# A change to a kernel

A Trainium2 kernel in raw Bass for eight cores. Each change is traced through the code before it is run; then its result is given, and at the end why.

## The inputs

From the reference program:

~~~python
D_MODEL = 1024
BATCH = 2
SEQ = 8192
DEPTH = 1
CHUNK = 64
N_LEFT_CHUNKS = 8
BAND = (N_LEFT_CHUNKS + 1) * CHUNK
MIX_WIDTH = D_MODEL
CONV_WIDTH = MIX_WIDTH // 2
ATTN_WIDTH = MIX_WIDTH - CONV_WIDTH
HEAD_DIM = 64
N_HEADS = ATTN_WIDTH // HEAD_DIM
CONV_KERNEL = 31
MAX_REL = 128
D_FF = 2816
FFN_CONV_KERNEL = 3
IN_COLS = 2 * CONV_WIDTH + 3 * ATTN_WIDTH
EPS = 1e-6
NEG_INF = -1e30
kernel_name = "chunk_causal_conformer_hybrid_block"
def setup_inputs(seed: int = 0) -> dict:
    key = jax.random.key(seed)
    ks = jax.random.split(key, 20)
    L = DEPTH
    nrm = jax.random.normal
    f32 = jnp.float32
    return {
        "x": nrm(ks[0], (BATCH, SEQ, D_MODEL), f32),
        "norm_mix_pre": 1.0 + 0.05 * nrm(ks[1], (L, D_MODEL), f32),
        "w_in": nrm(ks[2], (L, D_MODEL, IN_COLS), f32) * D_MODEL ** -0.5,
        "conv_dw_w": nrm(ks[3], (L, CONV_KERNEL, CONV_WIDTH), f32) * CONV_KERNEL ** -0.5,
        "conv_dw_b": 0.01 * nrm(ks[4], (L, CONV_WIDTH), f32),
        "conv_ln_g": 1.0 + 0.05 * nrm(ks[5], (L, CONV_WIDTH), f32),
        "conv_ln_b": 0.01 * nrm(ks[6], (L, CONV_WIDTH), f32),
        "rel_bias": 0.5 * nrm(ks[7], (L, N_HEADS, 2 * MAX_REL + 1), f32),
        "w_out": nrm(ks[8], (L, MIX_WIDTH, D_MODEL), f32) * MIX_WIDTH ** -0.5,
        "norm_mix_post": 1.0 + 0.05 * nrm(ks[9], (L, D_MODEL), f32),
        "norm_ffn_pre": 1.0 + 0.05 * nrm(ks[10], (L, D_MODEL), f32),
        "w_up": nrm(ks[11], (L, D_MODEL, 2 * D_FF), f32) * D_MODEL ** -0.5,
        "ffn_dw_w": nrm(ks[12], (L, FFN_CONV_KERNEL, 2 * D_FF), f32) * FFN_CONV_KERNEL ** -0.5,
        "ffn_dw_b": 0.01 * nrm(ks[13], (L, 2 * D_FF), f32),
        "w_down": nrm(ks[14], (L, D_FF, D_MODEL), f32) * D_FF ** -0.5,
        "norm_ffn_post": 1.0 + 0.05 * nrm(ks[15], (L, D_MODEL), f32),
    }
~~~

## The kernel

This version passes the check below. Parts that the changes do not touch are left out, as marked.

~~~python
import numpy as np
from contextlib import ExitStack
import concourse.bass as bass
import concourse.mybir as mybir
from concourse.bass_utils import run_bass_kernel_spmd
F32 = mybir.dt.float32
BF16 = mybir.dt.bfloat16
AF = mybir.ActivationFunctionType
ALU = mybir.AluOpType
D = 1024
NT = 21
NQ = 17
QC = NQ * 128
OWN = 2048
DFF = 2816
EPS = 1e-6
NB = 53200
GR = 128
FINE, FINE_END = 9216, 12288
NH = 260
NO = 257
class Sched:
    def __init__(self, nc, es):
        self.nc = nc
        self.es = es
        self.eng = {"pe": nc.tensor, "act": nc.scalar, "dve": nc.vector,
                    "pool": nc.gpsimd, "sp": nc.sync}
        self.sem = {e: es.enter_context(nc.semaphore("s_" + e)) for e in self.eng}
# ... lines 29 to 31 left out
        self.rd = {}
# ... lines 33 to 47 left out
        row = 16384 if name == "ps" else NB * 4
        off = (int(ap.offset) * esz) % row
        free = sorted([(s * esz, n) for s, n in dims[1:] if n > 1 and s != 0], reverse=True)
        runs = []
        def walk(o, d):
            span = sum(s * (n - 1) for s, n in d) + esz
            full = esz
            for s, n in d:
                full *= n
            if not d or full * 2 >= span or span <= 2 * GR:
                runs.append((o, o + span))
                return
            s, n = d[0]
            for i in range(n):
                walk(o + i * s, d[1:])
# ... lines 63 to 74 left out
    def _need(self, e, tok, out):
        if tok is None:
            return
        sem, name, val, peng = tok
        if peng == "pe" and e == "pe":
            return
        if self.known[e].get(name, 0) >= val:
            return
        cur = out.get(name)
        if cur is None or cur[2] < val:
            out[name] = tok
    def _emit_waits(self, e, need):
        kn = self.known[e]
        for name, tok in need.items():
            if kn.get(name, 0) >= tok[2]:
                continue
            self.eng[e].wait_ge(tok[0], tok[2])
            kn[name] = tok[2]
            for n, v in self.snap.get((name, tok[2]), {}).items():
                if kn.get(n, 0) < v:
                    kn[n] = v
# ... lines 96 to 110 left out
    def _record(self, tok, rc, wc):
        for c in rc:
            r = self.rd.get(c)
            if r is None:
                r = self.rd[c] = {}
            cur = r.get(tok[1])
            if cur is None or cur[2] < tok[2]:
                r[tok[1]] = tok
        for c in wc:
            self.wr[c] = tok
            self.rd[c] = {}
    def _cl(self, aps):
        out = []
        for a in aps:
            out += self.cells(a)
        return out
    def op(self, e, fn, reads=(), writes=()):
        rc, wc = self._cl(reads), self._cl(writes)
        self._deps(e, rc, wc)
        ins = fn(self.eng[e])
        self.cnt[e] += 1
        ins.then_inc(self.sem[e], 1)
        tok = (self.sem[e], "s_" + e, self.cnt[e], e)
        self.snap[(tok[1], tok[2])] = dict(self.known[e])
        self._record(tok, rc, wc)
        self.ninst[e] += 1
    def mm(self, fn, reads=(), writes=(), last=True):
        e = "pe"
        rc, wc = self._cl(reads), self._cl(writes)
        self._deps(e, rc, wc)
        ins = fn(self.eng[e])
        self.ninst[e] += 1
        tok = (self.sem[e], "s_pe", self.cnt[e] + 1, e)
        if last:
            self.cnt[e] += 1
            ins.then_inc(self.sem[e], 1)
            self.snap[(tok[1], tok[2])] = dict(self.known[e])
        self._record(tok, rc, wc)
    def dma(self, q, slot, fn, reads=(), writes=()):
        if slot not in self.dsem:
            self.dsem[slot] = [self.es.enter_context(self.nc.semaphore("d_" + slot)), 0]
        rc, wc = self._cl(reads), self._cl(writes)
        self._deps(q, rc, wc, self.dlast.get(slot))
        ins = fn(self.eng[q])
        ds = self.dsem[slot]
        ins.then_inc(ds[0], 16)
        ds[1] += 16
        tok = (ds[0], "d_" + slot, ds[1], None)
        self.dlast[slot] = tok
        self.snap[(tok[1], tok[2])] = dict(self.known[q])
        self._record(tok, rc, wc)
def cat(*lists):
    out = []
    for l in lists:
        out += list(l)
    return out
def build_program():
    nc = bass.Bass("TRN2", target_bir_lowering=False)
    dr = lambda name, shape, dt=F32, kind="ExternalInput": nc.dram_tensor(name, shape, dt, kind=kind).ap()
# ... lines 170 to 184 left out
    h1s = nc.dram_tensor("h1s", [OWN, D], F32).ap()
    scr1 = nc.dram_tensor("scr1", [4, 128, 8, NH], BF16).ap()
    scr2 = nc.dram_tensor("scr2", [4, 8, 128, 288], BF16).ap()
    with ExitStack() as es:
        S = Sched(nc, es)
        big = es.enter_context(nc.sbuf_tensor("big", [128, NB], F32))
        PS = es.enter_context(nc.psum_tensor("ps", [128, 8, 512], F32))
        def view(off, shape, dt):
            n = int(np.prod(shape))
            nb = n * (4 if dt == F32 else 2)
            assert off % 4 == 0 and nb % 4 == 0 and off + nb <= NB * 4, (off, nb)
            ap = big[:, off // 4:(off + nb) // 4]
            if dt != F32:
                ap = ap.bitcast(dt)
            if len(shape) == 2:
                ap = ap.rearrange("p (a b) -> p a b", a=shape[0])
            elif len(shape) == 3:
                ap = ap.rearrange("p (a b c) -> p a b c", a=shape[0], b=shape[1])
            return ap
        ident_f = view(0, [128], F32)
        ident_b = view(512, [128], BF16)
        smat = view(768, [128], BF16)
        gbA = view(1024, [1024], F32)
# ... lines 208 to 211 left out
        nh1 = view(10308, [1], F32)
        rden = view(10312, [8], F32)
        stat = view(10344, [448], F32)
        stat_i = [0]
        def newstat():
            i = stat_i[0]
            stat_i[0] += 1
            assert stat_i[0] <= 448
            return stat[:, i:i + 1]
        E = view(12288, [8, 1024], BF16)
        kT = view(28672, [4, 13 * 128], BF16)
        V1 = view(41984, [13, 8, 65], BF16)
        qT = [view(55552 + i * 4096, [4, 512], BF16) for i in range(2)]
        qh = view(63744, [4, 32], BF16)
        pT_ring = [view(64000 + i * 2048, [2, 512], BF16) for i in range(3)]
        attn_tok = view(70144, [4, 512], BF16)
        T = [view(64000 + i * 10240, [40, 16, 8], BF16) for i in range(2)]
        hin = view(84480, [4, 8, NH], BF16)
        cs = view(74240, [32, NO], BF16)
        attn_outT = view(90752, [4, QC], BF16)
        conv_outT = view(108160, [4, QC], BF16)
        hglu = view(108160, [4, 8, NH], BF16)
        cf = view(108160, [32, NO], F32)
        stage = view(125568, [4, 8, NO], BF16)
        mvr = [view(142080 + i * 1152, [NO], F32) for i in range(2)]
        cb_ring = [view(144384 + i * 1152, [2, NO], BF16) for i in range(3)]
        csq_ring = [view(147840 + i * 1152, [2, NO], BF16) for i in range(3)]
        etmp = [view(143360 + i * 2560, [640], F32) for i in range(3)]
        uT = {2: view(124800, [8, 512], BF16), 1: view(132992, [8, 128], BF16), 0: view(135040, [8, 512], BF16)}
        for i in range(3):
            uT[3 + i] = view(176256 + i * 8192, [8, 512], BF16)
        W_qkv = view(151680, [8, 1536], BF16)
        wsh = view(200832, [160, 8], BF16)
        mexp = view(203392, [16, 8], BF16)
        W_glu = view(12288, [8, 1024], BF16)
        xring = [view(28672 + i * 4096, [1024], F32) for i in range(4)]
# ... lines 248 to 258 left out
        NRING, PF = 8, 6
# ... lines 260 to 266 left out
        w_in_v = w_in_d.rearrange("(k p) c -> p k c", p=128)
        slot_of = lambda w: 12 if w == 0 else (w - 1) % 12
        psb = lambda b: PS[:, b, :]
        psb16 = lambda b: PS[:, b, :].bitcast(BF16)
        ring_i = [0]
        def nbank(n=6):
            i = ring_i[0] % n
            ring_i[0] += 1
            return i
        def rstd_from(ssq, out, n_feat):
            tmp = newstat()
            S.op("pool", lambda e: e.tensor_scalar(out=tmp, in0=ssq, scalar1=1.0 / n_feat, scalar2=EPS, op0=ALU.mult, op1=ALU.add),
                 [ssq], [tmp])
            S.op("pool", lambda e: e.tensor_tensor(out=out, in0=tmp, in1=nh1, op=ALU.pow), [tmp, nh1], [out])
# ... lines 281 to 284 left out
        def x_dma(w):
            i = pos[w] % 4
            S.dma("sp", "xt%d" % i, lambda e: e.dma_start(out=xring[i], in_=xw[w * 128:(w + 1) * 128, :]), [], [xring[i]])
        def s1a(w):
            i = pos[w] % 4
            xt, ub = xring[i], ubr[i]
            ssq, r = newstat(), newstat()
            S.op("act", lambda e: e.activation(out=junk1, in_=xt, func=AF.Square, accum_out=ssq), [xt], [junk1, ssq])
            rstd_from(ssq, r, D)
            S.op("dve", lambda e: e.scalar_tensor_tensor(out=ub, in0=xt, scalar=r, in1=gbA, op0=ALU.mult, op1=ALU.mult),
                 [xt, r, gbA], [ub])
        def s1b(w):
            ub = ubr[pos[w] % 4]
            pt = psb16(6 + pos[w] % 2)
            for k in range(8):
                S.mm(lambda e, k=k: e.transpose(out=pt[:, k * 128:(k + 1) * 128], in_=ub[:, k * 128:(k + 1) * 128], identity=ident_b),
                     [ub[:, k * 128:(k + 1) * 128], ident_b], [pt], last=(k == 7))
        def s1c(w):
            pt = psb16(6 + pos[w] % 2)
            g = grp_of(w)
            j = w - g0_of[g]
            dst = uT[g][:, :, j * 128:(j + 1) * 128]
            S.op("act", lambda e: e.copy(out=dst, in_=pt.rearrange("p (k t) -> p k t", k=8)), [pt], [dst])
        for w in order[:4]:
            x_dma(w)
        S.dma("act", "c_g0", lambda e: e.dma_start(out=gbA, in_=gvec_d[0:1, :].partition_broadcast(128)), [], [gbA])
        S.dma("act", "c_id", lambda e: e.dma_start(out=ident_f, in_=ident_d), [], [ident_f])
        S.op("pool", lambda e: e.memset(nh1, -0.5), [], [nh1])
        for k in range(8):
            S.dma("pool", "wg%d" % k, lambda e, k=k: e.dma_start(out=W_glu[:, k, :], in_=w_in_v[:, k, 0:1024]), [], [W_glu[:, k, :]])
        S.op("dve", lambda e: e.tensor_copy(out=ident_b, in_=ident_f), [ident_f], [ident_b])
        for w in order[:4]:
            s1a(w)
        for w in order[4:8]:
            x_dma(w)
        S.dma("act", "c_flag", lambda e: e.dma_start(out=flag, in_=flag_d), [], [flag])
        S.dma("act", "c_cvt", lambda e: e.dma_start(out=cvt, in_=cvt_d.rearrange("p (a b) -> p a b", a=3)), [], [cvt])
        S.dma("act", "c_fdw", lambda e: e.dma_start(out=fdw, in_=fdw_d.rearrange("p (a b) -> p a b", a=44)), [], [fdw])
        for w in order[:4]:
            s1b(w)
            s1c(w)
        for w in order[4:6]:
            s1a(w)
        nxt = [8, 6, 4, 4]
        def adv_dma():
            if nxt[0] < len(order):
                x_dma(order[nxt[0]])
                nxt[0] += 1
        def adv_a():
            if nxt[1] < len(order):
                s1a(order[nxt[1]])
                nxt[1] += 1
        def hookfn(lim):
            def f():
                if nxt[2] < lim:
                    w = order[nxt[2]]
                    nxt[2] += 1
                    s1b(w)
                    s1c(w)
                    adv_a()
                    adv_dma()
            return f
        def glu(g, hook, first=False):
            lo = 96 if g == 1 else 0
            N = 32 if g == 1 else 512
            n0 = 0 if g == 1 else 4 + 64 * (g - 2)
            nn = N // 8
            rhs = lambda k: uT[g][:, k, lo:lo + N]
            def fin(c, bg, bv):
                sg = sigr[c % 2][:, :N]
                S.op("act", lambda e: e.activation(out=sg, in_=psb(bg)[:, :N], func=AF.Sigmoid), [psb(bg)], [sg])
                dst = hglu[:, c, :, n0:n0 + nn]
                S.op("dve", lambda e: e.tensor_tensor(out=dst.rearrange("p s n -> p n s"), in0=psb(bv)[:, :N].rearrange("p (n s) -> p n s", s=8),
                                                      in1=sg.rearrange("p (n s) -> p n s", s=8), op=ALU.mult), [psb(bv), sg], [dst])
            def blk(col, b, ks):
                for k in ks:
                    S.mm(lambda e, k=k: e.matmul(psb(b)[:, :N], lhsT=W_glu[:, k, col:col + 128], rhs=rhs(k), start=(k == 0), stop=(k == 7)),
                         [W_glu[:, k, col:col + 128], rhs(k)], [psb(b)], last=(k == 7))
            cols = [((4 + c) * 128, c * 128) for c in range(4)]
            if first:
                banks = [nbank() for _ in range(6)]
                for k in range(8):
                    for j in range(6):
                        blk(cols[j // 2][j % 2], banks[j], [k])
                for c in range(3):
                    fin(c, banks[2 * c], banks[2 * c + 1])
                    hook()
                cs_ = [3]
            else:
                cs_ = [0, 1, 2, 3]
            for c in cs_:
                bg, bv = nbank(), nbank()
                blk(cols[c][0], bg, range(8))
                if g != 1:
                    hook()
                blk(cols[c][1], bv, range(8))
                fin(c, bg, bv)
                if c % 2 == 0 or g == 1:
                    hook()
                if g == 5:
                    S.dma("sp", "hst%d" % c, lambda e, c=c: e.dma_start(out=scr1[c], in_=hglu[:, c, :, :]), [hglu[:, c, :, :]], [("scr1", c)])
                    S.dma("sp", "hld%d" % c, lambda e, c=c: e.dma_start(
                        out=hin[:, c, :, :], in_=scr1[c].rearrange("(b c) s n -> (c s) b n", c=16)), [("scr1", c)], [hin[:, c, :, :]])
        def build_T(cc):
            dst = T[cc % 2]
            S.op("dve", lambda e: e.tensor_tensor(out=dst, in0=wsh[:, cc * 40:(cc + 1) * 40, :].unsqueeze(2).to_broadcast([128, 40, 16, 8]),
                                                  in1=mexp.unsqueeze(1).to_broadcast([128, 40, 16, 8]), op=ALU.mult), [wsh, mexp], [dst])
        glu(2, hookfn(9), first=True)
        for k in range(8):
            S.dma("pool", "wq%d" % k, lambda e, k=k: e.dma_start(out=W_qkv[:, k, :], in_=w_in_v[:, k, 1024:2560]), [], [W_qkv[:, k, :]])
        S.dma("pool", "c_wsh", lambda e: e.dma_start(out=wsh, in_=wsh_d.rearrange("p (a b) -> p a b", b=8)), [], [wsh])
        S.dma("pool", "c_mexp", lambda e: e.dma_start(out=mexp, in_=mexp_d.rearrange("p (a b) -> p a b", b=8)), [], [mexp])
        S.dma("pool", "c_smat", lambda e: e.dma_start(out=smat, in_=smat_d), [], [smat])
        glu(1, hookfn(9))
        while nxt[2] < 9:
            hookfn(9)()
        glu(3, hookfn(13))
        while nxt[2] < 13:
            hookfn(13)()
        glu(4, hookfn(17))
        while nxt[2] < 17:
            hookfn(17)()
        build_T(0)
        build_T(1)
        glu(5, hookfn(21))
        while nxt[2] < 21:
            hookfn(21)()
        S.op("pool", lambda e: e.memset(V1[:, :, :, 64:65], 1.0), [], [V1])
        for a, b in ((0, 4), (12, 13)):
            S.op("pool", lambda e, a=a, b=b: e.tensor_scalar(out=V1[:, a:b, :, 64:65], in0=V1[:, a:b, :, 64:65], scalar1=flag, scalar2=1e-30,
                                                             op0=ALU.mult, op1=ALU.max), [V1[:, a:b, :, 64:65], flag], [V1[:, a:b, :, 64:65]])
        def build_E(h):
            et = etmp[h % 3]
            S.dma("sp", "et%d" % (h % 3), lambda e: e.dma_start(out=et, in_=biasT_d[h]), [], [et])
            S.op("act", lambda e: e.activation(out=E[:, h, 0:640], in_=et, func=AF.Exp), [et], [E[:, h, 0:640]])
            S.op("pool", lambda e: e.tensor_copy(out=E[:, h, 640:1024], in_=E[:, h, 0:384]), [E[:, h, 0:384]], [E[:, h, 640:1024]])
        flip = [0, True]
        def evac(dst, src, eng=None):
            if eng is None:
                eng = ("dve", "act")[flip[0] % 2] if flip[1] else "dve"
                flip[0] += 1
            if eng == "act":
                S.op("act", lambda e: e.copy(out=dst, in_=src), [src], [dst])
            else:
                S.op("dve", lambda e: e.tensor_copy(out=dst, in_=src), [src], [dst])
        def proj(g, lo, N, col, bank):
            b = bank()
            for k in range(8):
                S.mm(lambda e, k=k: e.matmul(psb(b)[:, :N], lhsT=W_qkv[:, k, col:col + 128], rhs=uT[g][:, k, lo:lo + N], start=(k == 0), stop=(k == 7)),
                     [W_qkv[:, k, col:col + 128], uT[g][:, k, lo:lo + N]], [psb(b)], last=(k == 7))
            return b
        def qkv(g, bank, eng=None):
            nt = 1 if g == 1 else 4
            N = nt * 128
            w0 = g0_of[g]
            for c in range(4):
                b = proj(g, 0, N, 512 + c * 128, bank)
                if g == 0:
                    evac(kT[:, c, 12 * 128:13 * 128], psb(b)[:, 0:128], eng)
                    evac(kT[:, c, 0:384], psb(b)[:, 128:512], eng)
                else:
                    s = slot_of(w0) * 128
                    evac(kT[:, c, s:s + N], psb(b)[:, :N], eng)
                yield
            if g >= 1:
                for c in range(4):
                    if g == 1:
                        b = proj(g, 96, 32, c * 128, bank)
                        evac(qh[:, c, :], psb(b)[:, :32], eng)
                    else:
                        b = proj(g, 0, 512, c * 128, bank)
                        evac(qT[g % 2][:, c, :], psb(b)[:, :], eng)
                    yield
            if g == 4:
                S.op("pool", lambda e: e.memset(V1[:, 0:4, :, 64:65], 1.0), [], [V1[:, 0:4, :, 64:65]])
            for j in range(nt):
                b = bank()
                for k in range(8):
                    S.mm(lambda e, k=k: e.matmul(psb(b), lhsT=uT[g][:, k, j * 128:(j + 1) * 128], rhs=W_qkv[:, k, 1024:1536], start=(k == 0), stop=(k == 7)),
                         [W_qkv[:, k, 1024:1536], uT[g][:, k, j * 128:(j + 1) * 128]], [psb(b)], last=(k == 7))
                evac(V1[:, slot_of(w0 + j), :, 0:64], psb(b).rearrange("p (h d) -> p h d", h=8), eng)
                yield
        hcount = [0]
        for g in (0, 1, 2):
            for _ in qkv(g, nbank):
                hcount[0] += 1
                if hcount[0] % 3 == 0 and hcount[0] // 3 <= 8:
                    build_E(hcount[0] // 3 - 1)
        def conv_stats(u):
            for j in range(2):
                blk = 2 * u + j
                for bank, src in ((6, cb_ring[u % 3]), (7, csq_ring[u % 3])):
                    S.mm(lambda e, bank=bank, src=src, j=j: e.matmul(psb(bank)[:, :NO], lhsT=smat, rhs=src[:, j, :], start=(blk == 0), stop=(blk == 31)),
                         [smat, src[:, j, :]], [psb(bank)], last=(j == 1))
        for u in range(16):
            cc = u // 4
            if u % 4 == 0 and cc >= 2:
                build_T(cc)
            pr = u % 3
            for j in range(2):
                bl = (2 * u + j) % 8
                for m in range(5):
                    S.mm(lambda e, j=j, bl=bl, m=m: e.matmul(
                        PS[:, 2 * pr + j, (m // 4):NO], lhsT=T[cc % 2][:, bl * 5 + m, :, :].rearrange("p c r -> p (c r)"),
                        rhs=hin[:, cc, bl, (3 - m if m < 4 else 0):(3 - m + NO if m < 4 else NO - 1)], start=(m == 0), stop=(m == 4)),
                         [T[cc % 2][:, bl * 5 + m, :, :], hin[:, cc, bl, :]], [psb(2 * pr + j)], last=(j == 1 and m == 4))
            pp = PS[:, 2 * pr:2 * pr + 2, 0:NO]
            c2 = cf[:, 2 * u:2 * u + 2, :]
            S.op("dve", lambda e: e.tensor_tensor(out=c2, in0=pp, in1=cvt[:, 0, 2 * u:2 * u + 2].unsqueeze(2).to_broadcast([128, 2, NO]), op=ALU.add),
                 [pp, cvt], [c2])
            for j in range(2):
                S.op("act", lambda e, j=j: e.activation(out=csq_ring[u % 3][:, j, :], in_=PS[:, 2 * pr + j, 0:NO], func=AF.Square,
                                                        bias=cvt[:, 0, 2 * u + j:2 * u + j + 1]), [psb(2 * pr + j), cvt], [csq_ring[u % 3][:, j, :]])
            S.op("dve", lambda e: e.tensor_copy(out=cb_ring[u % 3], in_=c2), [c2], [cb_ring[u % 3]])
            if u >= 2:
                conv_stats(u - 2)
        conv_stats(14)
        conv_stats(15)
        mean, var = mvr
        S.op("act", lambda e: e.mul(out=mean, in_=psb(6)[:, :NO], mul=1.0 / 512), [psb(6)], [mean])
        S.op("dve", lambda e: e.tensor_tensor(out=var, in0=mean, in1=mean, op=ALU.mult), [mean], [var])
        S.op("dve", lambda e: e.scalar_tensor_tensor(out=var, in0=psb(7)[:, :NO], scalar=1.0 / 512, in1=var, op0=ALU.mult, op1=ALU.subtract),
             [psb(7), var], [var])
        S.op("dve", lambda e: e.tensor_scalar(out=var, in0=var, scalar1=0.0, scalar2=EPS, op0=ALU.max, op1=ALU.add), [var], [var])
        S.op("act", lambda e: e.activation(out=var, in_=var, func=AF.Ln), [var], [var])
        S.op("act", lambda e: e.activation(out=var, in_=var, func=AF.Exp, scale=-0.5), [var], [var])
        rstdv = var
        def center(q):
            z = cf[:, 4 * q:4 * q + 4, :]
            S.op("pool", lambda e: e.tensor_tensor(out=z, in0=z, in1=mean.unsqueeze(1).to_broadcast([128, 4, NO]), op=ALU.subtract), [z, mean], [z])
        def scale(q):
            z = cf[:, 4 * q:4 * q + 4, :]
            S.op("dve", lambda e: e.tensor_tensor(out=z, in0=z, in1=rstdv.unsqueeze(1).to_broadcast([128, 4, NO]), op=ALU.mult), [z, rstdv], [z])
        def silu(cc):
            for b in range(8 * cc, 8 * cc + 8):
                S.op("act", lambda e, b=b: e.activation(out=cs[:, b, :], in_=cf[:, b, :], func=AF.Silu, scale=cvt[:, 1, b:b + 1], bias=cvt[:, 2, b:b + 1]),
                     [cf[:, b, :], cvt], [cs[:, b, :]])
        def cs_store(cc):
            S.dma("sp", "cst%d" % cc, lambda e: e.dma_start(out=scr2[cc].rearrange("b q n -> q b n")[:, :, 0:NO], in_=cs[:, 8 * cc:8 * cc + 8, :]),
                  [cs[:, 8 * cc:8 * cc + 8, :]], [("scr2", cc)])
        def stage_ld(cc):
            S.dma("sp", "cld%d" % cc, lambda e: e.dma_start(out=stage[:, cc, :, :],
                                                            in_=scr2[cc].rearrange("b (c r) n -> (b c) r n", r=8)[:, :, 0:NO]),
                  [("scr2", cc)], [stage[:, cc, :, :]])
        def reorder(cc, g):
            src = stage[:, cc, :, 1 + 64 * g:65 + 64 * g]
            dst = conv_outT[:, cc, 128 + 512 * g:128 + 512 * (g + 1)]
            S.op("pool", lambda e: e.tensor_copy(out=dst.rearrange("p (n r) -> p r n", r=8), in_=src), [src], [dst])
        def reorder_h():
            S.op("pool", lambda e: e.memset(conv_outT[:, :, 0:126], 0.0), [], [conv_outT[:, :, 0:126]])
            S.op("pool", lambda e: e.tensor_copy(out=conv_outT[:, :, 126:128], in_=stage[:, :, 6:8, 0:1].rearrange("p c r n -> p c (r n)")),
                 [stage[:, :, 6:8, 0:1]], [conv_outT[:, :, 126:128]])
        hooks = {}
        def at(step, f, *a):
            hooks.setdefault(step, []).append(lambda: f(*a))
        for q in range(8):
            at(1 + q, center, q)
            at(4 + q, scale, q)
        SIL = 15
        for cc in range(4):
            at(SIL, silu, cc)
        for cc in range(4):
            at(SIL, cs_store, cc)
            at(SIL + 4 + cc, stage_ld, cc)
        at(SIL + 12, reorder_h)
        for g in range(4):
            for cc in range(4):
                at(SIL + 13 + g * 4 + cc, reorder, cc, g)
        QL = 32
        S.op("pool", lambda e: e.memset(attn_outT[:, :, 0:128 - QL], 0.0), [], [attn_outT[:, :, 0:128 - QL]])
        sp2 = [PS[:, 0:2, :], PS[:, 2:4, :]]
        obank = [psb(6), psb(7)]
        gen_i = [0]
        def gbank():
            gen_i[0] += 1
            return 4 + gen_i[0] % 2
        PACKS = [(4, [(0, 0, 1), (5, 1, 3)]), (3, [(1, 0, 2), (6, 2, 2)]), (2, [(2, 0, 3), (7, 3, 1)]), (1, [(3, 0, 4)]), (0, [(4, 0, 4)])]
        atok = lambda h: attn_tok[:, :, h * 64:(h + 1) * 64]
        for hp in range(4):
            pp = sp2[hp % 2]
            pT = pT_ring[hp % 3]
            for hh in range(2):
                p0 = hh * 64
                for j in range(5):
                    kk = slot_of(4 - j) * 128
                    S.mm(lambda e, hh=hh, p0=p0, j=j, kk=kk: e.matmul(pp[:, hh, j * QL:(j + 1) * QL], lhsT=kT[p0:p0 + 64, hp, kk:kk + 128],
                                                                      rhs=qh[p0:p0 + 64, hp, :], start=(j == 0), stop=(j == 4), skip_group_check=True),
                         [kT[:, hp, kk:kk + 128], qh[:, hp, :]], [pp[:, hh, :]], last=(j == 4 and hh == 1))
            px = pT[:, :, 0:5 * QL]
            S.op("act", lambda e: e.activation(out=px, in_=pp[:, :, 0:5 * QL], func=AF.Exp, scale=0.125), [pp], [px])
            ev = E[:, 2 * hp:2 * hp + 2, 0:640].rearrange("p h (j x) -> p h j x", x=128)[:, :, :, 128 - QL:128]
            px4 = px.rearrange("p h (j x) -> p h j x", x=QL)
            S.op("dve", lambda e: e.tensor_tensor(out=px4, in0=px4, in1=ev, op=ALU.mult), [px, E[:, 2 * hp:2 * hp + 2, 0:640]], [px])
            for hh in range(2):
                h = 2 * hp + hh
                for j in range(5):
                    S.mm(lambda e, hh=hh, h=h, j=j: e.matmul(obank[hh][0:QL, 0:65], lhsT=pT[:, hh, j * QL:(j + 1) * QL], rhs=V1[:, slot_of(4 - j), h, :],
                                                             start=(j == 0), stop=(j == 4), skip_group_check=True),
                         [px, V1[:, slot_of(4 - j), h, :]], [obank[hh]], last=(j == 4))
                rd = rden[0:QL, hh * 4:hh * 4 + 1]
                S.op("dve", lambda e, hh=hh, rd=rd: e.reciprocal(out=rd, in_=obank[hh][0:QL, 64:65]), [obank[hh]], [rden])
                S.op("dve", lambda e, hh=hh, rd=rd, h=h: e.tensor_tensor(out=attn_tok[0:QL, 0, h * 64:(h + 1) * 64], in0=obank[hh][0:QL, 0:64],
                                                                        in1=rd.to_broadcast([QL, 64]), op=ALU.mult),
                     [obank[hh], rden], [attn_tok[:, 0, h * 64:(h + 1) * 64]])
        b = gbank()
        for c in range(4):
            S.mm(lambda e, c=c: e.transpose(out=psb16(b)[:, c * QL:(c + 1) * QL], in_=attn_tok[0:QL, 0, c * 128:(c + 1) * 128],
                                            identity=ident_b[0:QL, 0:QL]), [attn_tok[:, 0, :], ident_b], [psb(b)], last=(c == 3))
        S.op("act", lambda e: e.copy(out=attn_outT[:, :, 128 - QL:128], in_=psb16(b)[:, 0:4 * QL].rearrange("p (c t) -> p c t", c=4)),
             [psb(b)], [attn_outT[:, :, 128 - QL:128]])
        def attention(g, filler, per, s0):
            n0 = g0_of[g]
            steps = [(hp, pk) for hp in range(4) for pk in range(5)]
            def fill(n):
                for _ in range(n):
                    next(filler, None)
            def score(si):
                hp, pk = steps[si]
                e0, segs = PACKS[pk]
                pp = sp2[si % 2]
                for hh in range(2):
                    p0 = hh * 64
                    o_ = 0
                    for x, (j, i0, ni) in enumerate(segs):
                        kk = slot_of(n0 - 4 + j) * 128
                        S.mm(lambda e, hh=hh, p0=p0, kk=kk, o_=o_, i0=i0, ni=ni, x=x: e.matmul(
                            pp[:, hh, o_:o_ + ni * 128], lhsT=kT[p0:p0 + 64, hp, kk:kk + 128], rhs=qT[g % 2][p0:p0 + 64, hp, i0 * 128:(i0 + ni) * 128],
                            start=(x == 0), stop=(x == len(segs) - 1), skip_group_check=True),
                             [kT[:, hp, kk:kk + 128], qT[g % 2][:, hp, i0 * 128:(i0 + ni) * 128]], [pp[:, hh, :]],
                             last=(hh == 1 and x == len(segs) - 1))
                        o_ += ni * 128
            def av(si):
                hp, pk = steps[si]
                e0, segs = PACKS[pk]
                pT = pT_ring[si % 3]
                for hh in range(2):
                    h = 2 * hp + hh
                    x = 0
                    for (j, i0, ni) in segs:
                        for i in range(i0, i0 + ni):
                            S.mm(lambda e, hh=hh, h=h, x=x, i=i, j=j: e.matmul(
                                obank[hh][:, i * 65:i * 65 + 65], lhsT=pT[:, hh, x * 128:(x + 1) * 128], rhs=V1[:, slot_of(n0 - 4 + j), h, :],
                                start=(pk == 0 and x == 0), stop=(pk == 4 and x == 3), skip_group_check=True),
                                 [pT[:, hh, x * 128:(x + 1) * 128], V1[:, slot_of(n0 - 4 + j), h, :]], [obank[hh]], last=(x == 3))
                            x += 1
                if pk == 4:
                    ov = PS[:, 6:8, 0:260].rearrange("p h (n d) -> p h n d", n=4)
                    rd = rden.rearrange("p (h n) -> p h n", h=2).unsqueeze(3)
                    S.op("dve", lambda e: e.reciprocal(out=rd, in_=ov[:, :, :, 64:65]), obank, [rden])
                    dst = attn_tok[:, :, 2 * hp * 64:(2 * hp + 2) * 64]
                    S.op("dve", lambda e: e.tensor_tensor(out=dst.rearrange("p n (h d) -> p h n d", h=2), in0=ov[:, :, :, 0:64],
                                                          in1=rd.to_broadcast([128, 2, 4, 64]), op=ALU.mult), cat(obank, [rden]), [dst])
            score(0)
            score(1)
            for si in range(20):
                hp, pk = steps[si]
                e0, segs = PACKS[pk]
                pp, pT = sp2[si % 2], pT_ring[si % 3]
                S.op("act", lambda e: e.activation(out=pT, in_=pp, func=AF.Exp, scale=0.125), [pp], [pT])
                S.op("dve", lambda e: e.tensor_tensor(out=pT, in0=pT, in1=E[:, 2 * hp:2 * hp + 2, e0 * 128:(e0 + 4) * 128], op=ALU.mult),
                     [pT, E[:, 2 * hp:2 * hp + 2, e0 * 128:(e0 + 4) * 128]], [pT])
                for f in hooks.pop(s0 + si, []):
                    f()
                if si + 2 < 20:
                    score(si + 2)
                flip[1] = not (g == 2 and si == SIL)
                fill(per(si))
                if si >= 1:
                    av(si - 1)
            av(19)
            fill(100)
            for n in range(4):
                b = gbank()
                for c in range(4):
                    S.mm(lambda e, c=c, n=n, b=b: e.transpose(out=psb16(b)[:, c * 128:(c + 1) * 128], in_=attn_tok[:, n, c * 128:(c + 1) * 128],
                                                              identity=ident_b), [attn_tok[:, n, c * 128:(c + 1) * 128], ident_b], [psb(b)], last=(c == 3))
                dst = attn_outT[:, :, (n0 + n - 4) * 128:(n0 + n - 3) * 128]
                S.op("dve", lambda e, b=b: e.tensor_copy(out=dst, in_=psb16(b)[:, 0:512].rearrange("p (c t) -> p c t", c=4)), [psb(b)], [dst])
        def per_a(si):
            return 8 if si == SIL else (1 if si < 4 else 0)
        def per_b(si):
            return 1 if si % 5 != 0 and si < 16 else 0
        attention(2, qkv(3, gbank), per_a, 0)
        attention(3, qkv(4, gbank), per_b, 20)
        attention(4, qkv(5, gbank), per_b, 40)
        w_out_v = w_out_d.rearrange("(k p) c -> p k c", p=128)
        for k in range(8):
            S.dma("pool", "wo%d" % k, lambda e, k=k: e.dma_start(out=W_out[:, k, :], in_=w_out_v[:, k, :]), [], [W_out[:, k, :]])
        S.dma("act", "c_g2", lambda e: e.dma_start(out=gbA, in_=gvec_d[2:3, :].partition_broadcast(128)), [], [gbA])
        S.dma("act", "c_g1", lambda e: e.dma_start(out=gbB, in_=gvec_d[1:2, :].partition_broadcast(128)), [], [gbB])
        attention(5, iter(()), lambda si: 0, 60)
        assert not hooks
        S.op("pool", lambda e: e.memset(u2T[:, :, 2050:2052], 0.0), [], [u2T[:, :, 2050:2052]])
        w_up_v = w_up_d.rearrange("(k p) c -> p k c", p=128)
        w_down_v = w_down_d.rearrange("(f p) c -> p f c", p=128)
        seq = [(H, j, iv) for H in range(2) for j in range(22) for iv in range(2)]
        def load_wup(si):
            H, j, iv = seq[si]
            cbk = (22 + j) if iv else j
            sl = si % NRING
            S.dma("pool", "wup%d" % sl, lambda e: e.dma_start(out=wring[sl], in_=w_up_v[:, :, cbk * 128:(cbk + 1) * 128]), [], [wring[sl]])
        pair = lambda i: 2 * ((i + 1) % 3)
        def a4_s0(i):
            w = i + 4
            xt = xt4[i % 3]
            S.dma("sp", "xu%d" % (i % 3), lambda e: e.dma_start(out=xt, in_=xw[w * 128:(w + 1) * 128, :]), [], [xt])
            for half in range(2):
                bk = pair(i) + half
                for k in range(8):
                    src = (conv_outT if k < 4 else attn_outT)[:, k % 4, i * 128:(i + 1) * 128]
                    S.mm(lambda e, k=k, half=half, src=src, bk=bk: e.matmul(psb(bk), lhsT=src, rhs=W_out[:, k, half * 512:(half + 1) * 512],
                                                                            start=(k == 0), stop=(k == 7)),
                         [src, W_out[:, k, half * 512:(half + 1) * 512]], [psb(bk)], last=(k == 7))
        def a4_s1(i):
            pp = PS[:, pair(i):pair(i) + 2, :]
            xt, h1 = xt4[i % 3], h1r4[i % 4]
            ssq, r = newstat(), newstat()
            S.op("act", lambda e: e.activation(out=junk4.rearrange("p (a b) -> p a b", a=2), in_=pp, func=AF.Square, accum_out=ssq), [pp], [junk4, ssq])
            rstd_from(ssq, r, D)
            for half in range(2):
                hs = slice(half * 512, (half + 1) * 512)
                S.op("dve", lambda e, half=half, hs=hs: e.scalar_tensor_tensor(out=h1[:, hs], in0=pp[:, half, :], scalar=r, in1=gbB[:, hs],
                                                                               op0=ALU.mult, op1=ALU.mult), [psb(pair(i) + half), r, gbB[:, hs]], [h1[:, hs]])
            S.op("dve", lambda e: e.tensor_tensor(out=h1, in0=h1, in1=xt, op=ALU.add), [h1, xt], [h1])
        def a4_s2(i):
            h1, ub = h1r4[i % 4], ub4[i % 2]
            if i >= 1:
                S.dma("sp", "h1w%d" % (i % 4), lambda e: e.dma_start(out=h1s[(i - 1) * 128:i * 128, :], in_=h1), [h1], [("h1s", i - 1)])
            ssq, r = newstat(), newstat()
            S.op("act", lambda e: e.activation(out=junk4, in_=h1, func=AF.Square, accum_out=ssq), [h1], [junk4, ssq])
            rstd_from(ssq, r, D)
            S.op("dve", lambda e: e.scalar_tensor_tensor(out=ub, in0=h1, scalar=r, in1=gbA, op0=ALU.mult, op1=ALU.mult), [h1, r, gbA], [ub])
        def a4_s2b(i):
            ub = ub4[i % 2]
            pt = psb16(6 + i % 2)
            for k in range(8):
                S.mm(lambda e, k=k: e.transpose(out=pt[:, k * 128:(k + 1) * 128], in_=ub[:, k * 128:(k + 1) * 128], identity=ident_b),
                     [ub, ident_b], [pt], last=(k == 7))
        def a4_s3(i):
            pt = psb16(6 + i % 2)
            ptv = pt.rearrange("p (k t) -> p k t", k=8)
            if i >= 1:
                dst = u2T[:, :, 2 + (i - 1) * 128:2 + i * 128]
                S.op("act", lambda e: e.copy(out=dst, in_=ptv), [pt], [dst])
            else:
                S.op("act", lambda e: e.activation(out=u2T[:, :, 0:2], in_=ptv[:, :, 126:128], func=AF.Identity, scale=flag), [pt, flag], [u2T[:, :, 0:2]])
        def a4_iter(t):
            if 0 <= t - 5 < NQ:
                a4_s3(t - 5)
            if 0 <= t - 4 < NQ:
                a4_s2b(t - 4)
            if 0 <= t - 3 < NQ:
                a4_s2(t - 3)
            if 0 <= t - 1 < NQ:
                a4_s1(t - 1)
            if t < NQ:
                a4_s0(t)
# ... lines 742 to 747 left out
        PU = [PS[:, 3 * i:3 * i + 3, :] for i in range(2)]
        PD = PS[:, 6:8, :]
# ... lines 750 to 833 left out
_CACHE = {}
# ... lines 835 to 843 left out
    c16, s, cc, b, m, r = np.ogrid[0:16, 0:8, 0:4, 0:8, 0:5, 0:8]
# ... lines 845 to 847 left out
    wsh = np.ascontiguousarray(np.where(ok, w[np.clip(30 - d, 0, 30), ch], f32(0.0)), dtype=f32).reshape(128, 1280)
    q = np.arange(128)
    mexp = (q[:, None] // 8 == q[None, :] // 8).astype(f32)
# ... lines 851 to 891 left out
~~~

## The check

Each version is built for the chip and then run in the instruction-level simulator with its race detector on. The run must end, and the outputs must be finite and agree with the reference within bounds. A version can fail by a data race, a semaphore race, a deadlock, NaN or inf, wrong values, a read of memory that it has not written, or a refusal by the build. The simulator fills memory that was never written with NaN and refuses most reads of bytes that still belong to an earlier tile.

## Change 1, to the kernel above

~~~diff
--- before.py
+++ after.py
@@ -225,7 +225,7 @@
         qh = view(63744, [4, 32], BF16)
         pT_ring = [view(64000 + i * 2048, [2, 512], BF16) for i in range(3)]
         attn_tok = view(70144, [4, 512], BF16)
-        T = [view(64000 + i * 10240, [40, 16, 8], BF16) for i in range(2)]
+        T = [view(64000 + i * 5120, [20, 16, 8], BF16) for i in range(4)]
         hin = view(84480, [4, 8, NH], BF16)
         cs = view(74240, [32, NO], BF16)
         attn_outT = view(90752, [4, QC], BF16)
@@ -325,7 +325,7 @@
             s1c(w)
         for w in order[4:6]:
             s1a(w)
-        nxt = [8, 6, 4, 4]
+        nxt = [8, 6, 4, 0]
         def adv_dma():
             if nxt[0] < len(order):
                 x_dma(order[nxt[0]])
@@ -343,6 +343,10 @@
                     s1c(w)
                     adv_a()
                     adv_dma()
+                    if nxt[3] < 8:
+                        k = nxt[3]
+                        nxt[3] += 1
+                        S.dma("pool", "wq%d" % k, lambda e: e.dma_start(out=W_qkv[:, k, :], in_=w_in_v[:, k, 1024:2560]), [], [W_qkv[:, k, :]])
             return f
         def glu(g, hook, first=False):
             lo = 96 if g == 1 else 0
@@ -386,12 +390,10 @@
                     S.dma("sp", "hld%d" % c, lambda e, c=c: e.dma_start(
                         out=hin[:, c, :, :], in_=scr1[c].rearrange("(b c) s n -> (c s) b n", c=16)), [("scr1", c)], [hin[:, c, :, :]])
         def build_T(cc):
-            dst = T[cc % 2]
-            S.op("dve", lambda e: e.tensor_tensor(out=dst, in0=wsh[:, cc * 40:(cc + 1) * 40, :].unsqueeze(2).to_broadcast([128, 40, 16, 8]),
-                                                  in1=mexp.unsqueeze(1).to_broadcast([128, 40, 16, 8]), op=ALU.mult), [wsh, mexp], [dst])
+            dst = T[cc % 4]
+            S.op("dve", lambda e: e.tensor_tensor(out=dst, in0=wsh[:, cc * 20:(cc + 1) * 20, :].unsqueeze(2).to_broadcast([128, 20, 16, 8]),
+                                                  in1=mexp.unsqueeze(1).to_broadcast([128, 20, 16, 8]), op=ALU.mult), [wsh, mexp], [dst])
         glu(2, hookfn(9), first=True)
-        for k in range(8):
-            S.dma("pool", "wq%d" % k, lambda e, k=k: e.dma_start(out=W_qkv[:, k, :], in_=w_in_v[:, k, 1024:2560]), [], [W_qkv[:, k, :]])
         S.dma("pool", "c_wsh", lambda e: e.dma_start(out=wsh, in_=wsh_d.rearrange("p (a b) -> p a b", b=8)), [], [wsh])
         S.dma("pool", "c_mexp", lambda e: e.dma_start(out=mexp, in_=mexp_d.rearrange("p (a b) -> p a b", b=8)), [], [mexp])
         S.dma("pool", "c_smat", lambda e: e.dma_start(out=smat, in_=smat_d), [], [smat])
@@ -404,8 +406,8 @@
         glu(4, hookfn(17))
         while nxt[2] < 17:
             hookfn(17)()
-        build_T(0)
-        build_T(1)
+        for q in range(4):
+            build_T(q)
         glu(5, hookfn(21))
         while nxt[2] < 21:
             hookfn(21)()
@@ -418,15 +420,25 @@
             S.dma("sp", "et%d" % (h % 3), lambda e: e.dma_start(out=et, in_=biasT_d[h]), [], [et])
             S.op("act", lambda e: e.activation(out=E[:, h, 0:640], in_=et, func=AF.Exp), [et], [E[:, h, 0:640]])
             S.op("pool", lambda e: e.tensor_copy(out=E[:, h, 640:1024], in_=E[:, h, 0:384]), [E[:, h, 0:384]], [E[:, h, 640:1024]])
-        flip = [0, True]
+        flip = [0, True, False]
+        pend = []
+        gen_i = [0]
         def evac(dst, src, eng=None):
             if eng is None:
                 eng = ("dve", "act")[flip[0] % 2] if flip[1] else "dve"
                 flip[0] += 1
-            if eng == "act":
-                S.op("act", lambda e: e.copy(out=dst, in_=src), [src], [dst])
+            def go():
+                if eng == "act":
+                    S.op("act", lambda e: e.copy(out=dst, in_=src), [src], [dst])
+                else:
+                    S.op("dve", lambda e: e.tensor_copy(out=dst, in_=src), [src], [dst])
+            if flip[2]:
+                pend.append((4 + gen_i[0] % 2, go))
             else:
-                S.op("dve", lambda e: e.tensor_copy(out=dst, in_=src), [src], [dst])
+                go()
+        def flush():
+            while pend:
+                pend.pop(0)[1]()
         def proj(g, lo, N, col, bank):
             b = bank()
             for k in range(8):
@@ -478,16 +490,15 @@
                          [smat, src[:, j, :]], [psb(bank)], last=(j == 1))
         for u in range(16):
             cc = u // 4
-            if u % 4 == 0 and cc >= 2:
-                build_T(cc)
             pr = u % 3
             for j in range(2):
                 bl = (2 * u + j) % 8
+                bt = (2 * u + j) % 4
                 for m in range(5):
-                    S.mm(lambda e, j=j, bl=bl, m=m: e.matmul(
-                        PS[:, 2 * pr + j, (m // 4):NO], lhsT=T[cc % 2][:, bl * 5 + m, :, :].rearrange("p c r -> p (c r)"),
+                    S.mm(lambda e, j=j, bl=bl, bt=bt, m=m: e.matmul(
+                        PS[:, 2 * pr + j, (m // 4):NO], lhsT=T[u // 2 % 4][:, bt * 5 + m, :, :].rearrange("p c r -> p (c r)"),
                         rhs=hin[:, cc, bl, (3 - m if m < 4 else 0):(3 - m + NO if m < 4 else NO - 1)], start=(m == 0), stop=(m == 4)),
-                         [T[cc % 2][:, bl * 5 + m, :, :], hin[:, cc, bl, :]], [psb(2 * pr + j)], last=(j == 1 and m == 4))
+                         [T[u // 2 % 4][:, bt * 5 + m, :, :], hin[:, cc, bl, :]], [psb(2 * pr + j)], last=(j == 1 and m == 4))
             pp = PS[:, 2 * pr:2 * pr + 2, 0:NO]
             c2 = cf[:, 2 * u:2 * u + 2, :]
             S.op("dve", lambda e: e.tensor_tensor(out=c2, in0=pp, in1=cvt[:, 0, 2 * u:2 * u + 2].unsqueeze(2).to_broadcast([128, 2, NO]), op=ALU.add),
@@ -496,6 +507,8 @@
                 S.op("act", lambda e, j=j: e.activation(out=csq_ring[u % 3][:, j, :], in_=PS[:, 2 * pr + j, 0:NO], func=AF.Square,
                                                         bias=cvt[:, 0, 2 * u + j:2 * u + j + 1]), [psb(2 * pr + j), cvt], [csq_ring[u % 3][:, j, :]])
             S.op("dve", lambda e: e.tensor_copy(out=cb_ring[u % 3], in_=c2), [c2], [cb_ring[u % 3]])
+            if u % 2 == 1 and u // 2 + 4 < 8:
+                build_T(u // 2 + 4)
             if u >= 2:
                 conv_stats(u - 2)
         conv_stats(14)
@@ -540,7 +553,7 @@
         for q in range(8):
             at(1 + q, center, q)
             at(4 + q, scale, q)
-        SIL = 15
+        SIL = 18
         for cc in range(4):
             at(SIL, silu, cc)
         for cc in range(4):
@@ -554,44 +567,59 @@
         S.op("pool", lambda e: e.memset(attn_outT[:, :, 0:128 - QL], 0.0), [], [attn_outT[:, :, 0:128 - QL]])
         sp2 = [PS[:, 0:2, :], PS[:, 2:4, :]]
         obank = [psb(6), psb(7)]
-        gen_i = [0]
         def gbank():
             gen_i[0] += 1
-            return 4 + gen_i[0] % 2
+            b = 4 + gen_i[0] % 2
+            while any(x[0] == b for x in pend):
+                pend.pop(0)[1]()
+            return b
         PACKS = [(4, [(0, 0, 1), (5, 1, 3)]), (3, [(1, 0, 2), (6, 2, 2)]), (2, [(2, 0, 3), (7, 3, 1)]), (1, [(3, 0, 4)]), (0, [(4, 0, 4)])]
         atok = lambda h: attn_tok[:, :, h * 64:(h + 1) * 64]
-        for hp in range(4):
-            pp = sp2[hp % 2]
-            pT = pT_ring[hp % 3]
+        htok = view(203648, [512], BF16)
+        def halo_score(hp):
+            b = gbank()
+            px = pT_h[hp % 2]
             for hh in range(2):
                 p0 = hh * 64
                 for j in range(5):
                     kk = slot_of(4 - j) * 128
-                    S.mm(lambda e, hh=hh, p0=p0, j=j, kk=kk: e.matmul(pp[:, hh, j * QL:(j + 1) * QL], lhsT=kT[p0:p0 + 64, hp, kk:kk + 128],
-                                                                      rhs=qh[p0:p0 + 64, hp, :], start=(j == 0), stop=(j == 4), skip_group_check=True),
-                         [kT[:, hp, kk:kk + 128], qh[:, hp, :]], [pp[:, hh, :]], last=(j == 4 and hh == 1))
-            px = pT[:, :, 0:5 * QL]
-            S.op("act", lambda e: e.activation(out=px, in_=pp[:, :, 0:5 * QL], func=AF.Exp, scale=0.125), [pp], [px])
+                    S.mm(lambda e, hh=hh, p0=p0, j=j, kk=kk, b=b: e.matmul(
+                        psb(b)[:, hh * 5 * QL + j * QL:hh * 5 * QL + (j + 1) * QL], lhsT=kT[p0:p0 + 64, hp, kk:kk + 128], rhs=qh[p0:p0 + 64, hp, :],
+                        start=(hh == 0 and j == 0), stop=(hh == 1 and j == 4), skip_group_check=True),
+                         [kT[:, hp, kk:kk + 128], qh[:, hp, :]], [psb(b)], last=(j == 4 and hh == 1))
+            S.op("act", lambda e: e.activation(out=px, in_=psb(b)[:, 0:10 * QL], func=AF.Exp, scale=0.125), [psb(b)], [px])
+            px4 = px.rearrange("p (h j x) -> p h j x", h=2, x=QL)
             ev = E[:, 2 * hp:2 * hp + 2, 0:640].rearrange("p h (j x) -> p h j x", x=128)[:, :, :, 128 - QL:128]
-            px4 = px.rearrange("p h (j x) -> p h j x", x=QL)
             S.op("dve", lambda e: e.tensor_tensor(out=px4, in0=px4, in1=ev, op=ALU.mult), [px, E[:, 2 * hp:2 * hp + 2, 0:640]], [px])
+        def halo_av(hp):
+            b = gbank()
+            px = pT_h[hp % 2]
             for hh in range(2):
                 h = 2 * hp + hh
                 for j in range(5):
-                    S.mm(lambda e, hh=hh, h=h, j=j: e.matmul(obank[hh][0:QL, 0:65], lhsT=pT[:, hh, j * QL:(j + 1) * QL], rhs=V1[:, slot_of(4 - j), h, :],
-                                                             start=(j == 0), stop=(j == 4), skip_group_check=True),
-                         [px, V1[:, slot_of(4 - j), h, :]], [obank[hh]], last=(j == 4))
-                rd = rden[0:QL, hh * 4:hh * 4 + 1]
-                S.op("dve", lambda e, hh=hh, rd=rd: e.reciprocal(out=rd, in_=obank[hh][0:QL, 64:65]), [obank[hh]], [rden])
-                S.op("dve", lambda e, hh=hh, rd=rd, h=h: e.tensor_tensor(out=attn_tok[0:QL, 0, h * 64:(h + 1) * 64], in0=obank[hh][0:QL, 0:64],
-                                                                        in1=rd.to_broadcast([QL, 64]), op=ALU.mult),
-                     [obank[hh], rden], [attn_tok[:, 0, h * 64:(h + 1) * 64]])
-        b = gbank()
-        for c in range(4):
-            S.mm(lambda e, c=c: e.transpose(out=psb16(b)[:, c * QL:(c + 1) * QL], in_=attn_tok[0:QL, 0, c * 128:(c + 1) * 128],
-                                            identity=ident_b[0:QL, 0:QL]), [attn_tok[:, 0, :], ident_b], [psb(b)], last=(c == 3))
-        S.op("act", lambda e: e.copy(out=attn_outT[:, :, 128 - QL:128], in_=psb16(b)[:, 0:4 * QL].rearrange("p (c t) -> p c t", c=4)),
-             [psb(b)], [attn_outT[:, :, 128 - QL:128]])
+                    S.mm(lambda e, hh=hh, h=h, j=j, b=b: e.matmul(
+                        psb(b)[0:QL, hh * 65:hh * 65 + 65], lhsT=px[:, (hh * 5 + j) * QL:(hh * 5 + j + 1) * QL], rhs=V1[:, slot_of(4 - j), h, :],
+                        start=(hh == 0 and j == 0), stop=(hh == 1 and j == 4), skip_group_check=True),
+                         [px, V1[:, slot_of(4 - j), h, :]], [psb(b)], last=(j == 4 and hh == 1))
+            ov = psb(b)[0:QL, 0:130].rearrange("p (h d) -> p h d", h=2)
+            rd = rdh[0:QL, :]
+            S.op("dve", lambda e: e.reciprocal(out=rd.unsqueeze(2), in_=ov[:, :, 64:65]), [psb(b)], [rd])
+            dst = htok[0:QL, 2 * hp * 64:(2 * hp + 2) * 64]
+            S.op("dve", lambda e: e.tensor_tensor(out=dst.rearrange("p (h d) -> p h d", h=2), in0=ov[:, :, 0:64],
+                                                  in1=rd.unsqueeze(2).to_broadcast([QL, 2, 64]), op=ALU.mult), [psb(b), rd], [dst])
+        def halo_out():
+            b = gbank()
+            for c in range(4):
+                S.mm(lambda e, c=c: e.transpose(out=psb16(b)[:, c * QL:(c + 1) * QL], in_=htok[0:QL, c * 128:(c + 1) * 128],
+                                                identity=ident_b[0:QL, 0:QL]), [htok, ident_b], [psb(b)], last=(c == 3))
+            dst = attn_outT[:, :, 128 - QL:128]
+            S.op("dve", lambda e: e.tensor_copy(out=dst, in_=psb16(b)[:, 0:4 * QL].rearrange("p (c t) -> p c t", c=4)), [psb(b)], [dst])
+        pT_h = [view(204672 + i * 640, [10 * QL], BF16) for i in range(2)]
+        rdh = view(12256, [2], F32)
+        for hp in range(4):
+            at(3 + 2 * hp, halo_score, hp)
+            at(4 + 2 * hp, halo_av, hp)
+        at(13, halo_out)
         def attention(g, filler, per, s0):
             n0 = g0_of[g]
             steps = [(hp, pk) for hp in range(4) for pk in range(5)]
@@ -647,10 +675,14 @@
                     f()
                 if si + 2 < 20:
                     score(si + 2)
+                flush()
                 flip[1] = not (g == 2 and si == SIL)
+                flip[2] = True
                 fill(per(si))
+                flip[2] = False
                 if si >= 1:
                     av(si - 1)
+            flush()
             av(19)
             fill(100)
             for n in range(4):
~~~

### Trace

1. Hunks in order.
- `T`: four views of `[20, 16, 8]` bf16 at 64000 + 5120·i.
- `nxt[3]` starts at 0; `hookfn` issues one `wq%d` DMA per advance; the old loop of eight is removed.
- `build_T`: 20 rows of `wsh` into `T[cc % 4]`; chunks 0..3 before `glu(5)`, 4..7 inside the conv loop.
- `evac` can defer its copy into `pend`; `flush`, `gen_i` moved up, `flip[2]`.
- Conv matmul: `T[u // 2 % 4]`, row `bt * 5 + m`.
- `SIL` 15 to 18.
- `gbank` drains `pend` entries of the bank it returns.
- Halo attention becomes hooks at steps 3..10 and 13, on banks 4/5, with new `htok`, `pT_h`, `rdh`.
- `attention`: `flush()` before `fill` and after the loop.

2. `T` size: 20·16·8·2 = 5120 bytes; four end at 84480, where `hin` starts. Old index: chunk `u // 4`, row `((2u+j) % 8)·5 + m`, which is `wsh` row `(2u+j)·5 + m`. New: chunk `u // 2`, row `((2u+j) % 4)·5 + m`; since 2u = 4·(u//2) + 2·(u%2), the `wsh` row is `20·(u//2) + ((2u+j)%4)·5 + m`, the same. u=3, j=1: chunk 1, bt=3, row 35+m. u=15, j=1: chunk 7 in `T[3]`, row 155+m. `build_T(4)` follows u=1, the last reader of `T[0]`, and u=8 reads it; `build_T(7)` follows u=7. `[dst]` is declared as a write, so it waits on the PE tokens. The indices agree.

3. `W_qkv` loads. Are all eight issued? `nxt[2]` runs from 4 to 21, seventeen advances; the first eight issue k=0..7, ending at `nxt[2]` = 12. `S.dma` calls its lambda at once, so `k` is current. First reader is `qkv(0)`, after `glu(5)`. Bytes 151680..176256 end where `uT[3]` begins.

4. Deferred evacuation. In attention `qkv(3..5)` call `gbank()` once, then `evac` once, so the tag `4 + gen_i[0] % 2` is the bank just written. With `per_a(18)` = 8: bank 5 pending, bank 4 pending, the third `gbank` returns 5 and pops entry 5 before the matmuls. Step 19 flushes the rest. In `attention(2)`, `fill` yields 4 (si 0..3) + 8 = 12 = 4 k + 4 q + 4 v. `per_b` gives twelve yields at si 1-4, 6-9, 11-14. `fill(100)` runs with `flip[2]` false. Hooks run before `flush()`, but a hook's `gbank` drains its own bank. At step 4, `halo_av` takes its bank after the si=3 fill; a pending entry of the other bank is flushed later that step. `eng` is a per-call closure. No stale bank.

5. Do the fillers overwrite what the moved halo still reads? The halo reads `slot_of(4 - j)`: w=4..0, slots 3, 2, 1, 0, 12. `g0_of` is left out; from `uT` shapes group 0 is w 0..3, group 1 is w 4, group 3 starts at w 9, slot 8, so its `kT` writes cover slots 8..11. Slot 12 stays; slots 0..3 are rewritten by `qkv(4)` from step 21. `qh` (63744..64000) is not rewritten. Halo ends at step 13.

6. `SIL` = 18. `cs` spans 74240..90688, clear of `attn_tok` (ends 74240) and `attn_outT` (90752). `scale` ends at step 11, `silu` at 18, `stage_ld` 22..25, `reorder_h` 30, `reorder` 31..46, below 80, so `assert not hooks` holds. `stage` (125568..142016) lies over `cf` (to 141056), last read by `silu`, and over `uT[0..2]`, dead by then. Declared cells order these.

7. New SBUF names. `htok` 203648..204672 follows `mexp` (203392 + 256). `pT_h` 204672..205952, under 53200·4 = 212800. `rdh` 12256..12264 lies past `stat` (10344 + 1792 = 12136). Whether left-out views (lines 208-211, 248-266) alias these is not printed. `px` is written whole (320 columns) by the Exp; `htok[0:QL]` is filled over hp 0..3 before `halo_out`, which reads only `htok[0:QL, ...]`; `rdh[0:QL, :]` is written before its use. `pT_h[0]` is read at step 4 and rewritten at step 7.

8. `halo_av` flags. One `start=True` at hh=0, j=0 clears the bank's bits on quadrant 0; hh=1, j=0 writes columns 65..129 with bits clear and overwrites, later j accumulate. The Trainium skill's page "PSUM — Partial Sum Buffer" gives this idiom for disjoint columns. `lhsT=px[...]` and `V1` both span 128 partitions, so all ten matmuls use one row tile. Each DVE instruction has one PSUM input. Sound.

9. `halo_score` operands. hh=0 reads `kT[0:64, ...]` and `qh[0:64, ...]`; hh=1 reads `kT[64:128, ...]` and `qh[64:128, ...]`. The page "TensorE: Matmul & The Clock Gate" states that the row position of a tile follows the start partition of the operands and that matmuls in distinct row groups run concurrently. So hh=0 and hh=1 are two row tiles. The old code wrote `pp[:, hh, ...]`, banks 0 and 1, one per row tile, as `score` still does. The new code writes `psb(b)[:, hh * 5 * QL + j * QL: ...]`: columns 0..159 from row tile 0, columns 160..319 from row tile 64, all 128 partitions, one bank. The flags are right, as in step 8; the question is the ordering.

10. Is anything between (hh=0, j=4) and (hh=1, j=0)? `_need` returns for `peng == "pe" and e == "pe"`, so no PE-to-PE wait is ever emitted, and `last=(j == 4 and hh == 1)` gives no increment after the first half to wait on. The operands `kT` and `qh` were ready long before. The PSUM page says different row tiles must not reach one bank at once, that software must synchronise them, and that such writes raise the collision error at 4 or more columns; these have 32. Start order of matmuls does not keep them apart, since the second begins while the first is in flight. The conflict arises at step 3, hp=0, and again for each hp.

11. `halo_out` transposes 32-partition inputs, all starting at partition 0, into even, aligned bf16 runs; one row tile. The DVE copy into `attn_outT[:, :, 96:128]` lies beside the memset of 0:96.

12. Weighing. Indices, loads, deferred copies and slots close. The one open fault is the pair of row tiles writing the same PSUM bank in `halo_score` with no wait, present on every schedule and met at the first halo hook. The forecast is a PSUM bank conflict; the doubt is whether the detector models row-tile collisions, which the Trainium skill does not say. A build refusal of the same pattern is less likely.

Verdict before the run: it fails with a data race (chance of passing: 27 in 100).

### Result

The version failed with a data race.

~~~text
PsumBankConflict: PSUM bank conflict (core 0): PE WRITE(ps) and the earlier PE WRITE(ps) both use PSUM bank 4, partitions 0-31, and nothing orders them: the earlier instruction is PE instruction #1005 and engine PE is only synchronized with PE instructions through #974. PSUM collision: two Tensor Engine matmuls from different row tiles (stationary operands at SBUF partitions 0 and 64, tiling mode 64x128) write the same PSUM bank quadrant (partitions 0-127 and 0-127) without ordering. The PE array runs different row tiles of one tiling mode concurrently; on trn2 this is NRT error 1004 (PSUM_COLLISION) at 4 or more fp32 columns per matmul and silently wrong sums at 1-2 columns.
Prior Instruction I-1995 :  PE Matmult out=[dt.float32@ps_set+2176:[[4096, 128], [1, 32]]] in=[dt.bfloat16@big_set+31872:[[106400, 64], [1, 32]], dt.bfloat16@big_set+15872:[[106400, 64], [1, 128]]] start_tensor_calc=False stop_tensor_calc=False tile_size=(64, 128) tile_position=(0, 0) 
Current Instruction I-1996 :  PE Matmult out=[dt.float32@ps_set+2208:[[4096, 128], [1, 32]]] in=[dt.bfloat16@big_set+6841472:[[106400, 64], [1, 32]], dt.bfloat16@big_set+6824320:[[106400, 64], [1, 128]]] start_tensor_calc=False stop_tensor_calc=False tile_size=(64, 128) tile_position=(64, 0) 
~~~

## Trying a fix

Steps 9 and 10 found this. I-1995 is `hp` 0, `hh` 0, `j` 4 (columns 128 to 159 of bank 4); I-1996 is `hh` 1, `j` 0 (column 160). Banks 4 and 5 give each row tile of `halo_score` its own bank again, without a wait.

~~~diff
--- before.py
+++ after.py
@@ -578,15 +578,18 @@
         htok = view(203648, [512], BF16)
         def halo_score(hp):
-            b = gbank()
+            gbank()
+            gbank()
             px = pT_h[hp % 2]
             for hh in range(2):
                 p0 = hh * 64
+                b = 4 + hh
                 for j in range(5):
                     kk = slot_of(4 - j) * 128
                     S.mm(lambda e, hh=hh, p0=p0, j=j, kk=kk, b=b: e.matmul(
-                        psb(b)[:, hh * 5 * QL + j * QL:hh * 5 * QL + (j + 1) * QL], lhsT=kT[p0:p0 + 64, hp, kk:kk + 128], rhs=qh[p0:p0 + 64, hp, :],
-                        start=(hh == 0 and j == 0), stop=(hh == 1 and j == 4), skip_group_check=True),
+                        psb(b)[:, j * QL:(j + 1) * QL], lhsT=kT[p0:p0 + 64, hp, kk:kk + 128], rhs=qh[p0:p0 + 64, hp, :],
+                        start=(j == 0), stop=(j == 4), skip_group_check=True),
                          [kT[:, hp, kk:kk + 128], qh[:, hp, :]], [psb(b)], last=(j == 4 and hh == 1))
-            S.op("act", lambda e: e.activation(out=px, in_=psb(b)[:, 0:10 * QL], func=AF.Exp, scale=0.125), [psb(b)], [px])
+            S.op("act", lambda e: e.activation(out=px.rearrange("p (h x) -> p h x", h=2), in_=PS[:, 4:6, 0:5 * QL], func=AF.Exp, scale=0.125),
+                 [psb(4), psb(5)], [px])
             px4 = px.rearrange("p (h j x) -> p h j x", h=2, x=QL)
             ev = E[:, 2 * hp:2 * hp + 2, 0:640].rearrange("p h (j x) -> p h j x", x=128)[:, :, :, 128 - QL:128]
~~~

Row tile 0 now writes only bank 4 and row tile 64 only bank 5, each with its own start flag, and the Exp reads both before either is reused. The two `gbank` calls drain both banks' deferred copies and leave the parity of `gen_i` as it was. The other halo matmuls use a single row tile each. What remains is a fault that this one hid, such as an alias of `htok` or `pT_h` with a view in left-out lines. Chance of passing: 85 in 100.

The patched version passed the check.

The pass confirms that separate banks remove the conflict in `halo_score`, and that no second fault shows in the simulator; the patched version was not run on a chip. It cures the fault and keeps the deferred halo. It gives up one free bank: each score now takes banks 4 and 5 together, so both must be drained first. `halo_av` and `halo_out` use one row tile each, so no other printed place needs mending.

## Why change 1 failed

The rule comes from the Trainium skill's page "PSUM — Partial Sum Buffer", and the message agrees: different row tiles must not write one bank at once, even in disjoint columns. Before the change `pp[:, hh, ...]` gave each row tile its own bank, so no wait was needed. By that page, a chip raises the collision error at 4 or more columns; these have 32 (not run on a chip).

The trace in hindsight. Steps 9 and 10 decided it.

Step 9 is false in "banks 0 and 1": the old `pp = sp2[hp % 2]` gave banks 0 and 1 for even hp, banks 2 and 3 for odd hp. Step 4 is false in its bank order at si 18: in the failing version four fills and nine halo calls make 13 `gbank` calls before it, so the first fill there takes bank 4, the second bank 5, and the third `gbank` returns 4 and pops entry 4. The patched version makes 17 calls, which gives the same order. The step's conclusion, that no bank is stale, stands.

The message settles step 12's doubt: the detector models row-tile collisions, and the build accepted the pattern. Step 5 inferred the left-out `g0_of`; step 7 left aliasing with left-out views open. The patched version keeps those addresses and passes in simulation.

To carry over. When matmul outputs are packed into one PSUM bank, compare the start partitions of their operands. Matmuls from different row tiles of one tiling mode that would write the same PSUM bank quadrant need separate banks, or a wait or an explicit drain between them; disjoint columns and correct start flags do not protect them.
